# A change to a kernel

A Trainium2 kernel in raw Bass. Each change is traced through the code before it is run; then its result is given, and at the end why.

## The inputs

From the reference program:

~~~python
D_MODEL = 1024
BATCH = 1
SEQ = 512
DEPTH = 1
D_MIX = D_MODEL
SB_HEAD_DIM = 64
D_SB = D_MIX // 2
SB_HEADS = D_SB // SB_HEAD_DIM
BLOCK_Q = 128
D_LRU = D_MIX // 4
LRU_BLOCKS = 4
LRU_BLOCK = D_LRU // LRU_BLOCKS
LRU_CONV_WIDTH = 4
LRU_C = 8.0
D_CONF = D_MIX // 4
CONF_CONV_WIDTH = 31
D_IN = 3 * D_SB + 2 * D_LRU + 2 * D_CONF
N_GROUPS = 4
EXPERTS_PER_GROUP = 8
N_EXPERTS = N_GROUPS * EXPERTS_PER_GROUP
TOP_K_FINE = 2
D_EXPERT = D_MODEL // 2
MOE_BLOCK = 256
EPS = 1e-6
CTX_LEN = 256
GRID_W = 64
MIX_W = D_MODEL
F_W = MIX_W // 2
F_GROUPS = 4
F_GROUP_W = F_W // F_GROUPS
DN_W = MIX_W - F_W
DN_HEADS = 4
DK = DN_W // DN_HEADS
DV = DN_W // DN_HEADS
QK_W = DN_HEADS * DK
V_W = DN_HEADS * DV
CONV_CH = 2 * QK_W + V_W
W_IN = F_W + CONV_CH + V_W + 4 * DN_HEADS
CONV_K = 3
CHUNK = 64
N_EXPERTS_2 = N_GROUPS * EXPERTS_PER_GROUP
TOP_K = 2
D_EXPERT_2 = D_MODEL // 2
MOE_BLOCK_2 = 128
_drawn_inputs = setup_inputs
def setup_inputs(seed=0):
    out = dict(first_inputs(seed))
    for name, value in second_inputs(seed + 1).items():
        if name != "x":
            out[name + "_2"] = value
    return out
def setup_inputs(seed=0):
    import zlib
    import numpy as np
    out = dict(_drawn_inputs(seed))
    spreads = {}
    factors = {'lru_ba': 8.0,
     'lru_bx': 6.032,
     'conf_ln_b': 3.786,
     'conf_pw_b': 2.976,
     'ctx_2': 8.0,
     'c_ctx_2': 8.0,
     'b_mod_2': 6.599,
     'norm1_g_2': 8.0,
     'onorm_g_2': 8.0,
     'norm2_g_2': 8.0,
     'b_group_2': 8.0,
     'b_router_2': 8.0,
     'final_g_2': 2.84}
    for name, (base, spread) in spreads.items():
        noise = np.random.default_rng([zlib.crc32(name.encode()), seed]).standard_normal(out[name].shape)
        drawn = base * np.exp(spread * noise) if base else spread * noise
        out[name] = jnp.asarray(drawn.astype(out[name].dtype))
    for name, factor in factors.items():
        out[name] = (out[name] * factor).astype(out[name].dtype)
    return out
~~~

## The kernel

This version passes the check below. Parts that the changes do not touch are left out, as marked.

~~~python
from contextlib import ExitStack
import concourse.bass as bass
from concourse import mybir
ALU = mybir.AluOpType
ACT = mybir.ActivationFunctionType
F32 = mybir.dt.float32
I32 = mybir.dt.int32
U32 = mybir.dt.uint32
AX = mybir.AxisListType.X
P = 128
T = 512
D = 1024
KD = D // P
TT = T // P
HD = 64
NH = 8
CTX = 256
TC = CTX // P
NE = 32
NG = 4
EG = NE // NG
DE = 512
CAP = 64
NOV = 2 * T // CAP - 1
# ... lines 25 to 34 left out
NB = [len(b) for b in BLOCKS]
# ... lines 36 to 38 left out
NBLK = [n + NOV for n in NB]
# ... lines 40 to 42 left out
NOWHERE = 8192.0
# ... lines 44 to 46 left out
LN_EXP = "natural_log_exp_and_others"
RING = 6
NR = NG + NE
PARAMS = [
    ("g1", KD), ("gq", 1), ("gk", 1), ("lcw", 2 * CW), ("lcb", 2), ("lba", 2), ("lbx", 2), ("lam", 2),
# ... lines 52 to 60 stand in the diff
for _name, _width in PARAMS:
# ... lines 62 to 64 left out
class Banks:
    def __init__(self, banks, full, free):
        self.banks, self.full, self.free, self.names = banks, full, free, []
    def deal(self, pe, name):
        n = len(self.names)
        if n >= len(self.banks):
            pe.wait_ge(self.free, n - len(self.banks) + 1)
        self.names.append(name)
        return self.banks[n % len(self.banks)]
    def at(self, name):
        return self.names.index(name) + 1
    def bank(self, name):
        return self.banks[self.names.index(name) % len(self.banks)]
def build(nc, a, out):
    with ExitStack() as ctx:
# ... lines 80 to 82 left out
        def S(name):
            if name not in sems:
                sems[name] = ctx.enter_context(nc.semaphore(name))
            return sems[name]
# ... lines 87 to 89 left out
        arena = sb("arena", [P, 6 * UNIT])
        par = sb("par", [P, NPAR])
        mats = sb("mats", [P, len(MATS), P])
        rw = sb("rw", [P, 2, KD, NR])
# ... lines 94 to 102 left out
        M = {n: mats[:, i, :] for i, n in enumerate(MATS)}
        def pcol(name, j=0, w=1):
            c = PCOL[name][0] + j
            return par[:, c:c + w]
        def area(slot, at, n):
            o = slot * UNIT + at
            return arena[:, o:o + n]
        def chunks(ap, w):
            return ap.rearrange("p (c n) -> p c n", n=w)
        def bc(ap, axis, shape):
            return ap.unsqueeze(axis).to_broadcast(shape)
# ... lines 114 to 119 left out
        eps, one, gq8, lam8, lamt = small(1), small(1), small(1), small(2), small(4)
        ssq, rstd, cs = small(4), small(4), small(2 * KD)
        mAn, mBn, mAp, mBp = small(KD), small(KD), small(KD), small(KD)
        aX, aC = small(KD), small(KD)
        mc = chunks(small(8 * KD), KD)
        MC = ["x0", "x1", "x3", "x4", "x3p", "x4p", "c0", "c1"]
# ... lines 126 to 129 left out
        slots_any = smalli[0:CAP, 0:54]
        homes_any = smalli[:, 54:108]
# ... lines 132 to 136 left out
        V = Banks(psum[0:4], S("full_v"), S("free_v"))
        C = Banks(psum[4:8], S("full_s"), S("free_s"))
# ... lines 139 to 154 left out
        U_K, U_Q, U_V, U_FX, U_Z, U_DFT = range(U_F, U_F + 6)
# ... lines 156 to 161 left out
        def unit(u, rows=KD):
# ... lines 163 to 226 left out
        lr, li, lt_, la = (chunks(area(4, 1024 * i, 1024), T) for i in range(4))
# ... lines 228 to 234 stand in the diff
        sg = [area(5, 512 * i, 512) for i in range(2)]
# ... lines 236 to 239 left out
        def route(n, w=None):
            o = rt[0]
            rt[0] += n
            assert rt[0] <= 4096
            ap = area(5, o, n)
            return chunks(ap, w) if w else ap
        lg = route(TT * NR, NR)
# ... lines 247 to 265 stand in the diff
        hT0 = chunks(area(0, 0, 4096), T)
        wkc, wvc = (chunks(area(i, 0, 4096), 512) for i in (0, 2))
        hTc = chunks(area(3, 0, 2048), CTX)
# ... lines 269 to 293 left out
        y2f, y2o = chunks(area(2, 0, 2048), T), zT
# ... lines 295 to 306 left out
        AB = slot(U_V, 0, 4096).rearrange("p (s g n) -> p s g n", s=TT, g=4)
# ... lines 308 to 312 left out
        TORDER = (1, 2, 0, 3)
# ... lines 314 to 321 left out
        def hd(ap, h):
            return ap[:, P * h:P * h + P]
# ... lines 324 to 338 left out
        def _(pe):
# ... lines 340 to 344 left out
            def colsum(banks, name, mat, tiles, ready, val, n=T):
                b = banks.deal(pe, name)
                pe.wait_ge(S(ready), val)
# ... lines 348 to 350 left out
            def feature(banks, name, w, col, ap, n=T):
                b = banks.deal(pe, name)
                for k in range(KD):
# ... lines 354 to 373 stand in the diff
                    mm = pe.matmul(hd(b, h), lhs(h) if callable(lhs) else hd(lhs, h),
                                   rhs(h) if callable(rhs) else hd(rhs, h), start=True, stop=True)
# ... lines 376 to 378 left out
            def context():
# ... lines 380 to 385 left out
                for k in range(KD):
                    r = 64 * (k % 2)
                    mm = pe.matmul(b[r:r + 16, 0:CTX], gw[:, k, :], hTc[:, k, :], start=(k < 2), stop=(k >= KD - 2),
                                   skip_group_check=True)
# ... lines 390 to 641 left out
            for h in range(NH):
# ... lines 643 to 645 left out
                if h + 2 < NH:
# ... lines 647 to 657 stand in the diff
                        if last:
                            mm.then_inc(V.full, 1)
                    if n == 0:
                        pe.wait_ge(S("outA_ready"), 4)
                        for t in range(TT):
                            part(t, range(4, 8), False)
                            if t == 1:
                                pe.wait_ge(S("o_taken"), NH // 2)
                                colsum(C, "ss_a", M["ones"], [sqA[:, k, :] for k in range(4)], "sq_y", 8)
                        pe.wait_ge(S("outA_ready"), 8)
# ... lines 668 to 684 stand in the diff
# ... lines 685 to 689 left out
                def gate_up(n):
# ... lines 691 to 696 left out
                    for c in range(KD):
                        x = xTs[u][:, CAP * c:CAP * c + CAP]
                        pe.matmul(GU[0:CAP, :], x, wg_[:, c, :], start=(c == 0), stop=(c == KD - 1),
                                  skip_group_check=True)
# ... lines 701 to 748 left out
                with nc.tensor.Fori(0, (NOV + 1) // 2) as i:
                    for q in range(2):
                        with pe.If(n_over > i * 2 + q):
# ... lines 752 to 774 left out
                            for c in range(4):
                                x = hTs[0][:, CAP * c:CAP * c + CAP]
                                pe.matmul(Y[0:CAP, :], x, wd_[:, c, 0:512], start=(c == 0), stop=(c == 3),
                                          skip_group_check=True)
                                mm = pe.matmul(Y[CAP:2 * CAP, :], x, wd_[:, c, 512:1024], start=(c == 0),
                                               stop=(c == 3), skip_group_check=True)
# ... lines 781 to 798 stand in the diff
                                       start=(s == 0), stop=(s == TT - 1))
                mm.then_inc(V.full, 1)
                if m:
# ... lines 802 to 808 left out
                    for i, name in enumerate(("rbase", "rcap")):
                        pe.matmul(b[:, NE * i:NE * i + NE], pcol(name)[0:NE].to_broadcast([NE, P]),
                                  of_rank[0:NE, 0:NE], start=True, stop=True)
# ... lines 812 to 821 stand in the diff
# ... lines 822 to 833 left out
            for k in range(KD):
# ... lines 835 to 840 stand in the diff
# ... lines 841 to 991 left out
# ... lines 992 to 1013 stand in the diff
        def _(sp):
# ... lines 1015 to 1030 left out
            def load_held(j):
                sp.dma_start(held[j], expert_weights[1][j][HELD]).then_inc(S("ctx_w"), 16)
# ... lines 1033 to 1068 left out
            sp.dma_start(x_tok, a["x"].rearrange("(t p) d -> p t d", p=P)).then_inc(S("x_again"), 16)
            def experts(m):
                load_e(m, 4)
# ... lines 1072 to 1088 stand in the diff
                expert = {}
                for off in range(6, len(STREAM[m])):
                    j, p = STREAM[m][off]
                    if m and j == 0:
                        expert[p] = sp.value_load(ordt[0:1, RANK[p]:RANK[p] + 1], min_val=0, max_val=NE - 1)
                    load_e(m, off, expert.get(p))
                beyond_y = S(f"beyond_y{m}")
                sp.wait_ge(S("routed"), m + 1)
                n_over = sp.value_load(ovt[0:1, NOV:NOV + 1], min_val=0, max_val=NOV)
                with nc.sync.Fori(0, (NOV + 1) // 2) as i:
                    for q in range(2):
                        with sp.If(n_over > i * 2 + q):
                            settle(sp, beyond_y, i * 2 + (q + 1))
                            e = sp.value_load(ovt[0:1, bass.ds(i * 2 + q, 1)], min_val=0, max_val=NE - 1)
                            for j, w in enumerate(expert_weights[m]):
                                src = w[bass.ds(e, 1)].rearrange("e p c n -> (e p) c n")
                                u = U_MOE[m] + len(STREAM[m]) + 3 * q + j
                                sp.dma_start(unit(u, src.shape[1]), src).then_inc(S(f"beyond_w{m}{q}"), 16)
                settle(sp, beyond_y, n_over + 2)
# ... lines 1108 to 1156 left out
            sp.dma_start(m5row, modd[0:1, 5 * D:6 * D].partition_broadcast(P)).then_inc(S("rows"), 16)
            sp.dma_start(b5row, a["bmod"][:, 5 * D:6 * D].partition_broadcast(P)).then_inc(S("rows"), 16)
            sp.dma_start(fgrow, a["fg"].partition_broadcast(P)).then_inc(S("rows"), 16)
# ... lines 1160 to 1163 left out
            sp.wait_ge(S("out1"), 16 * 2)
# ... lines 1165 to 1171 stand in the diff
                def gather(n):
# ... lines 1173 to 1185 left out
                        .then_inc(S(f"stored{u}"), 16)
# ... lines 1187 to 1194 stand in the diff
                n_over = pool.value_load(ovt[0:1, NOV:NOV + 1], min_val=0, max_val=NOV)
# ... lines 1196 to 1244 left out
        def _(act):
            def chain(ins):
                chained[0] += 1
                ins.then_inc(S("act_chain"), 1)
                act.wait_ge(S("act_chain"), chained[0])
            chained = [0]
            A = act.activation
            def take(name, banks=C):
                act.wait_ge(banks.full, banks.at(name))
                return banks.bank(name)
# ... lines 1255 to 1421 left out
            for h in range(NH):
# ... lines 1423 to 1426 left out
                for b, w in ((0, 512), (1, 512), (2, 256)):
                    A(wb[h % 2][:, 512 * b:512 * b + w], z[b][:, 0:w], ACT.Exp).then_inc(S("w_raw"), 1)
# ... lines 1429 to 1431 left out
                    squared(h // 2 - 2)
# ... lines 1433 to 1452 stand in the diff
                act.wait_ge(S("fine"), m + 1)
                A(ev, dv, ACT.Exp).then_inc(S("fine_exp"), 1)
                n0 = BASE[m]
                def take_y(n):
                    q = n % 2
                    act.wait_ge(S("y_done"), n0 + n + 1)
                    positive(act, S(f"stored{q}"), 16 * ((n0 + n) // 2))
                    A(ys[q], Y[:, :], ACT.Copy).then_inc(S("y_taken"), 1)
                def step(n, beside):
                    q = n % 2
                    act.wait_ge(S("gu_done"), n0 + n + 1)
                    positive(act, S("h_done"), n0 + n - 1)
                    A(sg[q][CAP:2 * CAP, :], GU[0:CAP, :], ACT.Silu).then_inc(S("silu_done"), 1)
                    next(beside, None)
                    if n:
                        take_y(n - 1)
                    act.wait_ge(S("ht_done"), n0 + n + 1)
                    A(hTs[q], HT[:, 0:4 * CAP], ACT.Copy).then_inc(S("hts_ready"), 1)
                beside = iter(()) if m else context()
                for n in range(NB[m]):
                    step(n, beside)
                    next(beside, None)
                take_y(NB[m] - 1)
                for _ in beside:
                    pass
                baton = S(f"beyond{m}")
                act.wait_ge(S("routed"), m + 1)
                act.wait_ge(S("stored0"), 16 * ((n0 + NB[m]) // 2))
                n_over = act.value_load(ovt[0:1, NOV:NOV + 1], min_val=0, max_val=NOV)
                with nc.scalar.Fori(0, NOV) as i:
                    with act.If(n_over > i):
                        act.wait_ge(baton, i * 8 + 20)
                        A(sg[0][CAP:2 * CAP, :], GU[0:CAP, :], ACT.Silu).then_inc(baton, 1)
                        act.wait_ge(baton, i * 8 + 23)
                        A(hTs[0], HT[:, 0:4 * CAP], ACT.Copy).then_inc(baton, 1)
# ... lines 1488 to 1496 stand in the diff
                if t < TT:
# ... lines 1498 to 1500 left out
                    A(rstd[:, t:t + 1], rstd[:, t:t + 1], ACT.Exp, scale=-0.5).then_inc(S("rms_ready"), 1)
                if t:
                    for half in range(2):
                        b = take(f"turnX{t - 1}{half}")
                        for j in range(4):
                            k = 4 * half + j
                            ins = A(hT0[:, k, P * (t - 1):P * t], hd(b, j), ACT.Identity, scale=aX[:, k:k + 1],
                                    bias=mc[:, MC.index("x0"), k:k + 1])
# ... lines 1509 to 1608 left out
# ... lines 1609 to 1616 stand in the diff
# ... lines 1617 to 1619 left out
                A(rstd[:, t:t + 1], ssq[:, t:t + 1], ACT.Sqrt, bias=eps, scale=1.0 / D).then_inc(S("rms4"), 1)
        @block.vector
        def _(dve):
            chained = [0]
            def chain(ins):
                chained[0] += 1
                ins.then_inc(S("dve_chain"), 1)
                dve.wait_ge(S("dve_chain"), chained[0])
            def take(name, banks=V):
                dve.wait_ge(banks.full, banks.at(name))
                return banks.bank(name)
            def own(name, banks=V):
                dve.wait_ge(banks.free, banks.at(name))
            def thin(name, n, sizes, buf):
                at = 0
                for i, size in enumerate(sizes):
                    b = take(f"{name}T{i}")
                    o = buf[0:n, at:at + size]
                    chain(CP(o, b[64:64 + n, 0:size]))
                    TTo(o, b[0:n, 0:size], o, ALU.add).then_inc(V.free, 1)
                    at += size
# ... lines 1641 to 1821 left out
            def qk_norm(n):
# ... lines 1823 to 1828 stand in the diff
            STT(lt_, lt_, -2.0, ld, ALU.mult, ALU.mult).then_inc(S("lru_q"), 1)
            TTo(li, li, xconv, ALU.mult)
            at = 0
            for n, more in enumerate((0, 5, 4, 5, 7, 7, 7, 7)):
                if n == 4:
                    modulation(0, 5)
                CP(qk[:, n, :], take(f"qk{n}")[:, :]).then_inc(V.free, 1)
# ... lines 1836 to 1888 left out
# ... lines 1889 to 1914 stand in the diff
                chain(TTo(oh, lc, bc(cm, 2, [P, TT, NG]), ALU.is_equal))
# ... lines 1916 to 1922 left out
                for t in range(TT):
# ... lines 1924 to 1932 stand in the diff
                TTo(dv, v8[:, :, 1], v8[:, :, 0], ALU.subtract).then_inc(S("fine"), 1)
# ... lines 1934 to 1938 left out
                io = bc(pcol("io32", 0, NE), 1, [P, TT, NE])
# ... lines 1940 to 1945 stand in the diff
# ... lines 1946 to 1958 left out
                if m:
# ... lines 1960 to 1970 left out
# ... lines 1971 to 1983 stand in the diff
# ... lines 1984 to 1995 left out
                TTo(m1, m1, sm, ALU.mult)
# ... lines 1997 to 2017 stand in the diff
# ... lines 2018 to 2026 left out
                def step(n):
                    q = n % 2
# ... lines 2029 to 2043 stand in the diff
# ... lines 2044 to 2054 left out
                with nc.vector.Fori(0, NOV) as i:
                    with dve.If(n_over > i):
# ... lines 2057 to 2063 left out
                        ins.then_inc(baton, 1)
# ... lines 2065 to 2078 stand in the diff
            CP(mBp, mc[:, MC.index("x3p"), :]).then_inc(S("gains"), 1)
            dve.wait_ge(S("gains"), 2)
# ... lines 2081 to 2083 left out
            for t in range(TT + 1):
                if t < TT:
                    dve.wait_ge(S(f"y_in{t}"), 16 + 32)
                    o = x_tok[:, t, :]
# ... lines 2088 to 2094 stand in the diff
                dve.wait_ge(S("root2"), i_ + 1)
                o = q2[:, n, :] if n < 4 else k2[:, n - 4, :]
                STT(o, co[i_ % 4], P ** -0.5 if n < 4 else 1.0, rootn[i_ % 2], ALU.mult, ALU.mult)\
# ... lines 2098 to 2103 stand in the diff
                    CP(gt[:, xs_], take("gates")[:, 0:16 * TT].rearrange("p (t n) -> p t n", n=16)).then_inc(V.free, 1)
# ... lines 2105 to 2107 left out
                    STT(gtot[:, xs_], gcum[:, xs_], -1.0, gcum[:, xs_], ALU.mult, ALU.min).then_inc(S("gate_neg"), 1)
                    dve.wait_ge(S("gate_ln"), 2)
                    chain(STT(gval[:, xs_], gcum[:, xs_], 0.0, gtot[:, xs_], ALU.max, ALU.add))
                    TTo(gval[:, xs_], gval[:, xs_], bc(nega, 1, [P, TT, 8]), ALU.mult).then_inc(S("gval"), 1)
# ... lines 2112 to 2262 left out
            for n in range(2):
                for i, t in enumerate(TORDER):
# ... lines 2265 to 2274 stand in the diff
                if t < TT:
# ... lines 2276 to 2299 left out
    return np.concatenate([np.broadcast_to(m[n], (P, P)).astype(np.float32) for n in MATS], axis=1)
# ... lines 2301 to 2314 left out
def kernel(**inputs):
# ... lines 2316 to 2324 left out
    def rows(v):
        return np.broadcast_to(v.reshape(1, -1), (P, v.size))
    def taps(w):
        return w.reshape(w.shape[0], -1, P).transpose(2, 1, 0).reshape(P, -1)
    parts = {
# ... lines 2330 to 2340 left out
        "dtb": rows(i["dt_bias_2"][0]), "alog": rows(i["a_log_2"][0]),
# ... lines 2342 to 2353 stand in the diff
    def down_rows(v):
        return np.concatenate([np.asarray(v, f32), np.zeros(P - len(v), f32)])[:, None]
    parts.update(keyr=rows(ahead), keyc=down_rows(ahead), iop=down_rows(by_e),
                 rbase=down_rows([CAP * FIRSTB[1][p] for p in at_rank]),
                 rcap=down_rows([CAP * (2 if p in TWICE_AT else 1) for p in at_rank]))
# ... lines 2359 to 2392 left out
~~~

## The check

Each version is built for the chip and then run in the instruction-level simulator with its race detector on. The run must end, and the outputs must be finite and agree with the reference within bounds. A version can fail by a data race, a semaphore race, a deadlock, NaN or inf, wrong values, a read of memory that it has not written, or a refusal by the build. The simulator fills memory that was never written with NaN and refuses most reads of bytes that still belong to an earlier tile.

## Change 1, to the kernel above

~~~diff
--- before.py
+++ after.py
@@ -52,9 +52,9 @@
     ("dww", 2 * FW), ("dwb", 2), ("lng", 2), ("lnb", 2), ("pwb", 2), ("gout", KD),
     ("g2n", KD), ("g2p", KD), ("h1n", KD), ("h2n", KD), ("h2p", KD), ("onorm", 1),
     ("cvec", 2 * KD), ("cw2", 12 * 9), ("rbias", NR), ("dtb", 8), ("alog", 8),
-    ("io32", NE), ("base0", NE), ("base1", NE), ("io4", NG), ("io15", NOV), ("bmc", 8 * KD), ("tokf", 2 * TT),
+    ("io32", NE), ("base0", NE), ("base1", NE), ("io4", NG), ("io15", NOV), ("bmc", 8 * KD), ("tokg", 2 * TT), ("toks", 2 * TT),
     ("io64", CAP), ("slot0", max(NBLK) + 1), ("keyr", NE), ("keyc", 1), ("iop", 1), ("rbase", 1), ("rcap", 1),
-    ("e16", 16), ("halfc", 1), ("gone", max(NBLK)),
+    ("e16", 16), ("halfc", 1),
 ]
 PCOL = {}
 NPAR = 0
@@ -228,7 +228,7 @@
         ld = chunks(area(5, 1024, 1024), T)
         x_tok = chunks(area(1, 0, 4096), D)
         xn_tok = chunks(area(2, 0, 4096), D)
-        hT3 = chunks(area(3, 0, 4096), T)
+        hT3 = chunks(area(4, 0, 4096), T)
         xg = [area(4, 1024 * i, 1024)[0:CAP] for i in range(2)]
         xTs = [area(4, 2048 + 512 * i, 512) for i in range(2)]
         hb = [area(4, 3072 + 512 * i, 512)[0:CAP] for i in range(2)]
@@ -247,19 +247,21 @@
         t16, oh, ex = route(16, NG), route(16, NG), route(16, NG)
         cm, mn, gi, wg = route(4), route(4), route(4), route(4)
         fs, v8, eidf, eid = route(32, EG), route(32, 8), route(8, 2), route(8, 2)
-        m1, m2, pick, rk, sm = (route(TT * NE, NE) for _ in range(5))
+        m1, m2, rk, sm = (route(TT * NE, NE) for _ in range(4))
+        pick_all = route(TT * NE)
+        pick = chunks(pick_all, NE)
         cnt, nov, ove, b1 = route(NE), route(NE), route(NE), route(NE)
         by_rank, of_rank, bc_row, key = (area(4, 2560 + 64 * i, 64) for i in range(4))
         dv, ev, den, s12 = route(4), route(4), route(4), route(8)
         ovf = route(16)
         fm = area(4, 0, NE * TT).rearrange("p (t g e) -> p t g e", t=TT, g=NG)
-        at_block = [chunks(area(4, 1024, 2 * TT * (n + 1)), n + 1) for n in NBLK]
-        in_block = [chunks(area(4, 1536, 2 * TT * n), n) for n in NBLK]
+        at_block = [chunks(area(4, 3072, 2 * TT * (n + 1)), n + 1) for n in NBLK]
+        from_block = [chunks(area(4, 1536, 2 * TT * (n + 1)), n + 1) for n in NBLK]
+        over = area(4, 256, NE * (T // CAP - 1)).rearrange("p (e j) -> p e j", e=NE)
         in_place = chunks(area(4, 2048, 2 * TT * CAP), CAP)
         place = route(2 * TT)
-        vacant, folded = (route(max(NBLK)) for _ in range(2))
-        logitsT = area(4, 3072, T)
-        ovc = area(4, 512, NOV * NE)[0:1].rearrange("p (i e) -> p i e", e=NE)
+        steps_ = route(max(NBLK))
+        ovc = area(4, 3520, NOV * NE)[0:1].rearrange("p (i e) -> p i e", e=NE)
         yg = [[area(2 - 2 * (t // 2), 2048 * (t % 2) + 1024 * k, 1024) for k in range(2)] for t in range(TT)]
         m5row, fgrow, b5row = area(3, 0, D), area(3, D, D), area(4, 0, D)
         fin = [area(3, 2048 + D * i, D) for i in range(2)]
@@ -354,20 +356,6 @@
                     mm = pe.matmul(b[:, 0:n], w[:, k, col:col + P], ap[:, k, :],
                                    start=(k == 0), stop=(k == KD - 1))
                 mm.then_inc(banks.full, 1)
-            def thin(name, n, w, sources, buf):
-                for i, (h, size) in enumerate(sources):
-                    b = V.deal(pe, f"{name}T{i}")
-                    for k in range(KD):
-                        r = 64 * (k % 2)
-                        mm = pe.matmul(b[r:r + n, 0:size], w[:, k, :], h[:, k, :], start=(k < 2), stop=(k >= KD - 2),
-                                       skip_group_check=True)
-                    mm.then_inc(V.full, 1)
-                b = V.deal(pe, name)
-                pe.wait_ge(V.free, V.at(f"{name}T{len(sources) - 1}"))
-                for t in range(sum(size for _, size in sources) // P):
-                    mm = pe.matmul(b[:, n * t:n * t + n], buf[0:n, P * t:P * t + P], M["ident"][0:n, 0:n],
-                                   start=True, stop=True)
-                mm.then_inc(V.full, 1)
             def four(banks, name, si, lhs, rhs):
                 b = banks.deal(pe, f"{name}{si}")
                 for h in range(4):
@@ -647,11 +635,42 @@
                     scores(h + 2)
             values(NH - 1)
             pe.wait_ge(S("w_raw"), 3 * NH)
+            def turn_tile(m, t):
+                pe.wait_ge(V.free, V.at(f"out{'AB'[m]}1{t}"))
+                for half in range(2):
+                    b = C.deal(pe, f"turn{m}{t}{half}")
+                    for j in range(4):
+                        k = 4 * half + j
+                        mm = pe.transpose(hd(b, j), x_tok[:, t, P * k:P * k + P], M["ident"])
+                    mm.then_inc(C.full, 1)
+            def logit_tile(m, t):
+                b = V.deal(pe, f"logits{m}{t}")
+                pe.wait_ge(C.free, C.at(f"turn{m}{t}1"))
+                for k in range(KD):
+                    mm = pe.matmul(b[:, 0:NR], hT3[:, k, P * t:P * t + P], rw[:, m, k, :], start=(k == 0),
+                                   stop=(k == KD - 1))
+                mm.then_inc(V.full, 1)
+            def with_tokens(m, order, part):
+                t0, t1, t2, t3 = order
+                part(t0)
+                part(t1)
+                turn_tile(m, t0)
+                part(t2)
+                turn_tile(m, t1)
+                logit_tile(m, t0)
+                turn_tile(m, t2)
+                part(t3)
+                logit_tile(m, t1)
+                turn_tile(m, t3)
+                logit_tile(m, t2)
+                logit_tile(m, t3)
             def project():
                 for n in range(2):
                     w = use(U_OUT + n)
-                    banks = [V.deal(pe, f"outA{n}{t}") for t in range(TT)]
+                    banks = [None if n else V.deal(pe, f"outA0{t}") for t in range(TT)]
                     def part(t, ks, last):
+                        if n:
+                            banks[t] = V.deal(pe, f"outA1{t}")
                         for k in ks:
                             mm = pe.matmul(banks[t][:, :], yT(k)[:, P * t:P * t + P], w[:, k, :],
                                            start=(k == 4), stop=(last and k == ks[-1]), skip_group_check=True)
@@ -668,17 +687,9 @@
                         for t in range(TT):
                             part(t, range(4), True)
                     else:
-                        for t in range(TT):
-                            part(t, (4, 5, 6, 7, 0, 1, 2, 3), True)
+                        with_tokens(0, range(TT), lambda t: part(t, (4, 5, 6, 7, 0, 1, 2, 3), True))
                     used(U_OUT + n, V, f"outA{n}{TT - 1}")
             project()
-            def turn(tag, ready):
-                pe.wait_ge(S(ready), TT)
-                for k in range(KD):
-                    b = C.deal(pe, f"{tag}{k}")
-                    for t in range(TT):
-                        mm = pe.transpose(b[:, P * t:P * t + P], xn_tok[:, t, P * k:P * k + P], M["ident"])
-                    mm.then_inc(C.full, 1)
             def experts(m):
                 n0, last = BASE[m], NB[m] - 1
                 def turn_x(n):
@@ -781,18 +792,12 @@
                             mm.then_inc(beyond_y, 1)
                             settle(pe, baton, at + 9)
             def moe(m):
-                turn(f"turn{m}_", f"xn{m}")
-                pe.wait_ge(C.free, C.at(f"turn{m}_{KD - 1}"))
-                thin(f"logits{m}", NR, rw[:, m], [(hT3, T)], logitsT)
                 b = V.deal(pe, f"rank{m}")
                 pe.wait_ge(S("picked"), m + 1)
-                for t in range(TT):
-                    for s in range(t + 1):
-                        pe.matmul(b[:, NE * t:NE * t + NE], M["lt"] if s == t else M["ones"], pick[:, s, :],
-                                  start=(s == 0), stop=(s == t))
+                pe.matmul(b[:, 0:NE * TT], M["lt"], pick_all, start=True, stop=False, skip_group_check=True)
                 for s in range(TT):
-                    mm = pe.matmul(b[:, NE * TT:NE * TT + NE], M["ones"], pick[:, s, :],
-                                   start=(s == 0), stop=(s == TT - 1))
+                    mm = pe.matmul(b[:, NE * (s + 1):NE * TT + NE], M["ones"], pick_all[:, 0:NE * (TT - s)], start=False,
+                                   stop=(s == TT - 1), skip_group_check=True)
                 if m:
                     for s in range(TT):
                         mm = pe.matmul(b[0:NE, NE * TT + NE:NE * TT + NE + 1], pick[:, s, :], M["ones"][:, 0:1],
@@ -812,10 +817,16 @@
                     pe.matmul(b[0:1, 2 * NE:3 * NE], pcol("iop")[0:NE], of_rank[0:NE, NE:2 * NE],
                               start=True, stop=True).then_inc(V.full, 1)
                 b = V.deal(pe, f"slots{m}")
-                pe.wait_ge(S("placed"), m + 1)
+                pe.wait_ge(S("placed"), 2 * m + 1)
+                for c in range(2 * TT):
+                    mm = pe.matmul(b[0:CAP, 0:NBLK[m] + 1], in_place[:, c, :], from_block[m][:, c, :],
+                                   start=(c == 0), stop=(c == 2 * TT - 1))
+                mm.then_inc(V.full, 1)
+                b = V.deal(pe, f"spots{m}")
+                pe.wait_ge(S("placed"), 2 * m + 2)
                 for c in range(2 * TT):
                     for r in (0, CAP):
-                        mm = pe.matmul(b[r:r + CAP, 0:NBLK[m]], in_place[:, c, :], in_block[m][:, c, :],
+                        mm = pe.matmul(b[r:r + CAP, 0:NBLK[m] + 1], in_place[:, c, :], at_block[m][:, c, :],
                                        start=(c == 0), stop=(c == 2 * TT - 1), skip_group_check=True)
                 mm.then_inc(V.full, 1)
                 experts(m)
@@ -835,6 +846,12 @@
                 r = 64 * (k % 2)
                 mm = pe.matmul(b[r:r + 16, :], gw[:, k, :], hT0[:, k, :], start=(k < 2), stop=(k >= KD - 2),
                                skip_group_check=True)
+            mm.then_inc(V.full, 1)
+            b = V.deal(pe, "shift")
+            pe.wait_ge(S("gains"), 2)
+            for k in range(KD):
+                mm = pe.matmul(b[:, 0:NR], mBn[:, k:k + 1].to_broadcast([P, P]), rw[:, 1, k, :], start=(k == 0),
+                               stop=(k == KD - 1))
             mm.then_inc(V.full, 1)
             def gate_columns():
                 b = V.deal(pe, "gates")
@@ -992,22 +1009,27 @@
             turn_o(1)
             for n in range(2):
                 w = use(U_OUT2 + n)
-                banks = {t: V.deal(pe, f"outB{n}{t}") for t in TORDER}
+                banks = {t: None if n else V.deal(pe, f"outB0{t}") for t in TORDER}
+                def part(t, ks):
+                    if n:
+                        banks[t] = V.deal(pe, f"outB1{t}")
+                    for k in ks:
+                        y = y2f[:, k, P * t:P * t + P] if k < 4 else y2o[:, k - 4, P * t:P * t + P]
+                        mm = pe.matmul(banks[t][:, :], y, w[:, k, :], start=(k == 0), stop=(k == KD - 1),
+                                       skip_group_check=True)
+                    if ks[-1] == KD - 1:
+                        mm.then_inc(V.full, 1)
                 if n == 0:
                     pe.wait_ge(V.free, V.at("dft3"))
-                for t in TORDER:
-                    for k in range(4):
-                        pe.matmul(banks[t][:, :], y2f[:, k, P * t:P * t + P], w[:, k, :], start=(k == 0), stop=False,
-                                  skip_group_check=True)
-                if n == 0:
+                    for t in TORDER:
+                        part(t, range(4))
                     turn_o(2)
                     turn_o(3)
-                for i, t in enumerate(TORDER):
-                    pe.wait_ge(S("outB_ready"), i + 1)
-                    for k in range(4):
-                        mm = pe.matmul(banks[t][:, :], y2o[:, k, P * t:P * t + P], w[:, 4 + k, :], start=False,
-                                       stop=(k == 3), skip_group_check=True)
-                    mm.then_inc(V.full, 1)
+                    for i, t in enumerate(TORDER):
+                        pe.wait_ge(S("outB_ready"), i + 1)
+                        part(t, range(4, KD))
+                else:
+                    with_tokens(1, TORDER, lambda t: part(t, range(KD)))
                 used(U_OUT2 + n, V, f"outB{n}{TORDER[-1]}")
             moe(1)
         @block.sync
@@ -1072,17 +1094,19 @@
                 load_e(m, 5)
                 if m == 0:
                     sp.dma_start(wkc, cols(a["w_in_2"], 2)).then_inc(S("ctx_w"), 16)
-                for t in range(TT):
-                    sp.wait_ge(S(f"xn{m}"), t + 1)
+                if m == 0:
+                    sp.wait_ge(V.full, V.at(f"outA1{TT - 1}"))
+                    sp.dma_start(hTc, a["ctxT"].rearrange("(c p) t -> p c t", p=P)).then_inc(S("ctx_in"), 16)
+                else:
+                    sp.wait_ge(V.free, V.at(f"outB1{TORDER[-1]}"))
+                    load_held(1)
+                for i, t in enumerate(TORDER if m else range(TT)):
+                    sp.wait_ge(S(f"xn{m}"), i + 1)
                     sp.dma_start(xnd[m][P * t:P * t + P, :], xn_tok[:, t, :]).then_inc(S("xn_out"), 16)
                 if m == 0:
-                    sp.wait_ge(V.full, V.at("logits0T0"))
-                    sp.dma_start(hTc, a["ctxT"].rearrange("(c p) t -> p c t", p=P)).then_inc(S("ctx_in"), 16)
                     sp.wait_ge(S("xn_out"), 16 * TT)
                     sp.dma_start(wvc, cols(a["w_in_2"], 3)).then_inc(S("ctx_w"), 16)
                 if m:
-                    sp.wait_ge(V.full, V.at("logits1T0"))
-                    load_held(1)
                     sp.wait_ge(S("xn_out"), 16 * TT * 2)
                     load_held(2)
                     sp.wait_ge(S("ordered"), 1)
@@ -1165,7 +1189,7 @@
         @block.gpsimd
         def _(pool):
             def experts(m):
-                pool.wait_ge(S("homes_in"), m + 1)
+                pool.wait_ge(V.free, V.at(f"slots{m}"))
                 pool.wait_ge(S("xn_out"), 16 * TT * (m + 1))
                 n0 = BASE[m]
                 halves = yd[m].rearrange("r (h n) -> (r h) n", h=2)
@@ -1187,8 +1211,8 @@
                 for n in range(NB[m] + 4):
                     if n < NB[m]:
                         gather(n)
-                    if n == 0:
-                        pool.wait_ge(V.free, V.at(f"slots{m}"))
+                    if n == 4:
+                        pool.wait_ge(V.free, V.at(f"spots{m}"))
                     if n >= 4:
                         scatter(n - 4)
                 baton = S(f"beyond{m}")
@@ -1433,20 +1457,16 @@
             squared(2)
             squared(3)
             take_root("ss_a", root_a, 512)
-            def norm_tok(ready, squares=xn_tok):
-                for t in range(TT):
-                    ready(t)
-                    ins = A(squares[:, t, :], x_tok[:, t, :], ACT.Square, accum_out=ssq[:, t:t + 1])
-                    chain(ins)
-                A(rstd, ssq, ACT.Sqrt, bias=eps, scale=1.0 / D).then_inc(S("rms_ready"), 1)
-            def turned(tag, dst, gain, shift):
-                for k in range(KD):
-                    b = take(f"{tag}{k}")
-                    if shift is None:
-                        A(dst[:, k, :], b[:, :], ACT.Copy, scale=gain[:, k:k + 1]).then_inc(C.free, 1)
-                    else:
-                        A(dst[:, k, :], b[:, :], ACT.Identity, scale=gain[:, k:k + 1],
-                          bias=shift[:, k:k + 1]).then_inc(C.free, 1)
+            def tokens(m, order):
+                act.preload_act_table_set(LN_EXP)
+                for t in order:
+                    act.wait_ge(V.free, V.at(f"out{'AB'[m]}1{t}"))
+                    chain(A(xn_tok[:, t, :], x_tok[:, t, :], ACT.Square, accum_out=ssq[:, t:t + 1]))
+                    for half in range(2):
+                        A(hT3[:, 4 * half:4 * half + 4, P * t:P * t + P], chunks(take(f"turn{m}{t}{half}")[:, :], P),
+                          ACT.Copy).then_inc(C.free, 1)
+                    chain(A(rstd[:, t:t + 1], ssq[:, t:t + 1], ACT.Ln, bias=eps, scale=1.0 / D))
+                    A(rstd[:, t:t + 1], rstd[:, t:t + 1], ACT.Exp, scale=-0.5).then_inc(S("rms_ready"), 1)
             def experts(m):
                 act.wait_ge(S("coarse"), m + 1)
                 A(ex, ex, ACT.Exp).then_inc(S("coarse_exp"), 1)
@@ -1488,9 +1508,7 @@
                         act.wait_ge(S(f"beyond_y{m}"), i + 3)
                         A(ys[0], Y[:, :], ACT.Copy).then_inc(baton, 1)
                         settle(act, S(f"beyond_st{m}"), (i + 1) * 16)
-            norm_tok(lambda t: act.wait_ge(V.free, V.at(f"outA1{t}")))
-            act.wait_ge(S("gains"), 1)
-            turned("turn0_", hT3, mAn, None)
+            tokens(0, range(TT))
             experts(0)
             act.preload_act_table_set(LN_EXP)
             for t in range(TT + 1):
@@ -1609,8 +1627,7 @@
             o_root(3)
             o_turned(2)
             o_turned(3)
-            norm_tok(lambda t: act.wait_ge(V.free, V.at(f"outB1{TORDER[-1]}")))
-            turned("turn1_", hT3, mAn, mBn)
+            tokens(1, TORDER)
             experts(1)
             for t in range(TT):
                 act.wait_ge(S("x4_ready"), t + 1)
@@ -1823,6 +1840,8 @@
                 dve.wait_ge(C.free, C.at(f"ss_qk{n}"))
                 STT(qk[:, n, :], qk[:, n, :], gq8 if n < 4 else pcol("gk"), root[:, n % 2, :], ALU.mult, ALU.mult)\
                     .then_inc(S("qk_ready"), 1)
+            dve.wait_ge(S("parts1"), 16 * 4)
+            TTo(rw[:, 0], rw[:, 0], bc(pcol("g2n", 0, KD), 2, [P, KD, NR]), ALU.mult)
             dve.wait_ge(S("lru_ta"), 2)
             chain(TS(ld, lt_, -1.0, 1.0, ALU.mult, ALU.add))
             chain(dve.reciprocal(ld, ld))
@@ -1889,26 +1908,38 @@
             taken(3)
             dve.wait_ge(C.free, C.at("ss_a"))
             y_norm(root_a, range(4))
+            CP(mAp, pcol("g2p", 0, KD)).then_inc(S("gains"), 1)
+            dve.wait_ge(S("mod_cols"), 16 * 8)
+            chain(TTo(mc, mc, chunks(pcol("bmc", 0, 8 * KD), KD), ALU.add))
+            for name, o in (("x1", aX), ("c1", aC)):
+                STT(o, mc[:, MC.index(name), :], 1.0, pcol("h1n", 0, KD), ALU.add, ALU.mult)
+            def normed(m, order, i):
+                dve.wait_ge(S("rms_ready"), 2 * TT * m + i + 1)
+                t = order[i]
+                TS(xn_tok[:, t, :], x_tok[:, t, :], rstd[:, t:t + 1], None, ALU.mult).then_inc(S(f"xn{m}"), 1)
+            def logit(m, order, i):
+                t = order[i]
+                b = take(f"logits{m}{t}")
+                dve.wait_ge(S("rms_ready"), 2 * TT * m + i + 1)
+                if m:
+                    STT(lg[:, t, :], b[:, 0:NR], rstd[:, t:t + 1], pcol("rbias", 0, NR), ALU.mult, ALU.add)\
+                        .then_inc(V.free, 1)
+                else:
+                    TS(lg[:, t, :], b[:, 0:NR], rstd[:, t:t + 1], None, ALU.mult).then_inc(V.free, 1)
             dve.wait_ge(S("x_again"), 16)
             for n in range(2):
                 for t in range(TT):
                     o = x_tok[:, t, 512 * n:512 * n + 512]
+                    if n and t == TT - 1:
+                        logit(0, range(TT), 0)
                     TTo(o, take(f"outA{n}{t}")[:, :], o, ALU.add).then_inc(V.free, 1)
-            def norm_tok(i, m):
-                dve.wait_ge(S("rms_ready"), i)
-                chain(dve.reciprocal(rstd, rstd))
-                for t in range(TT):
-                    TS(xn_tok[:, t, :], x_tok[:, t, :], rstd[:, t:t + 1], None, ALU.mult).then_inc(S(f"xn{m}"), 1)
-            def experts(m):
+                    if n and t:
+                        normed(0, range(TT), t - 1)
+            def experts(m, order):
                 gain, shift = mAp, (mBp if m else None)
-                thin(f"logits{m}", NR, [T], logitsT)
-                b = take(f"logits{m}")
-                L3 = b[:, 0:TT * NR].rearrange("p (t n) -> p t n", n=NR)
-                if m:
-                    TTo(lg, L3, bc(pcol("rbias", 0, NR), 1, [P, TT, NR]), ALU.add).then_inc(V.free, 1)
-                else:
-                    CP(lg, L3).then_inc(V.free, 1)
-                own(f"logits{m}")
+                for i in range(1, TT):
+                    logit(m, order, i)
+                own(f"logits{m}{order[-1]}")
                 lc = lg[:, :, 0:NG]
                 chain(dve.tensor_reduce(cm, lc, AX, ALU.max))
                 TTo(ex, lc, bc(cm, 2, [P, TT, NG]), ALU.subtract).then_inc(S("coarse"), 1)
@@ -1924,9 +1955,7 @@
                     ins = TTo(fm[:, t], lg[:, t, NG:NR].rearrange("p (g e) -> p g e", g=NG),
                               bc(oh[:, t, :], 2, [P, NG, EG]), ALU.mult)
                 chain(ins)
-                for t in range(TT):
-                    ins = dve.tensor_reduce(fs[:, t, :], fm[:, t].rearrange("p g e -> p e g"), AX, ALU.add)
-                chain(ins)
+                chain(dve.tensor_reduce(fs, fm.rearrange("p t g e -> p t e g"), AX, ALU.add))
                 for t in range(TT):
                     ins = dve.max(out=v8[:, t, :], in_=fs[:, t, :])
                 chain(ins)
@@ -1940,6 +1969,7 @@
                 TTo(m1, io, bc(eid[:, :, 0], 2, [P, TT, NE]), ALU.is_equal)
                 chain(TTo(m2, io, bc(eid[:, :, 1], 2, [P, TT, NE]), ALU.is_equal))
                 TTo(pick, m1, m2, ALU.add).then_inc(S("picked"), 1)
+                normed(m, order, TT - 1)
                 dve.wait_ge(S("fine_exp"), m + 1)
                 chain(TS(den, ev, 1.0, None, ALU.add))
                 chain(dve.reciprocal(den, den))
@@ -1971,13 +2001,10 @@
                     dve.sem_inc(V.free, 1)
                     home = bc_row[:, 0:NE]
                     chain(TTo(key[:, 0:NE], cnt, bc_row[:, NE:2 * NE], ALU.subtract))
-                    chain(TS(nov, key[:, 0:NE], 0.0, None, ALU.is_gt))
-                    for j in range(1, T // CAP - 1):
-                        chain(STT(nov, key[:, 0:NE], float(CAP * j), nov, ALU.is_gt, ALU.add))
-                else:
-                    chain(TS(nov, cnt, float(CAP), None, ALU.is_gt))
-                    for j in range(2, T // CAP):
-                        chain(STT(nov, cnt, float(CAP * j), nov, ALU.is_gt, ALU.add))
+                many = key[:, 0:NE] if m else cnt
+                o3 = [P, NE, T // CAP - 1]
+                chain(TTo(over, bc(many, 2, o3), bc(pcol("slot0", 1 - m, T // CAP - 1), 1, o3), ALU.is_gt))
+                chain(dve.tensor_reduce(nov, over, AX, ALU.add))
                 chain(dve.tensor_tensor_scan(out=ove, data0=M["ones"][:, 0:NE], data1=nov, initial=0.0,
                                              op0=ALU.mult, op1=ALU.add))
                 chain(TTo(b1, ove, nov, ALU.subtract))
@@ -1997,21 +2024,31 @@
                 chain(TTo(m2, m2, sm, ALU.mult))
                 dve.tensor_reduce(s12[:, 0:TT], m1, AX, ALU.add)
                 chain(dve.tensor_reduce(s12[:, TT:2 * TT], m2, AX, ALU.add))
-                nblk, at_, in_ = NBLK[m], at_block[m], in_block[m]
+                nblk, at_, from_ = NBLK[m], at_block[m], from_block[m]
                 at3 = [P, 2 * TT, nblk + 1]
                 chain(TTo(at_, bc(s12, 2, at3), bc(pcol("slot0", 0, nblk + 1), 1, at3), ALU.is_ge))
                 dve.tensor_reduce(place, at_, AX, ALU.add)
-                chain(TTo(in_, at_[:, :, 0:nblk], at_[:, :, 1:nblk + 1], ALU.subtract))
-                TTo(in_, in_, bc(pcol("tokf", 0, 2 * TT), 2, [P, 2 * TT, nblk]), ALU.mult)
+                chain(TTo(from_, at_, bc(pcol("tokg", 0, 2 * TT), 2, at3), ALU.mult))
                 chain(STT(place, place, -float(CAP), s12, ALU.mult, ALU.add))
                 TTo(in_place, bc(pcol("io64", 0, CAP), 1, [P, 2 * TT, CAP]), bc(place, 2, [P, 2 * TT, CAP]), ALU.is_equal)\
                     .then_inc(S("placed"), 1)
+                TTo(at_, at_, bc(pcol("toks", 0, 2 * TT), 2, at3), ALU.mult).then_inc(S("placed"), 1)
+                b = take(f"slots{m}")
+                step_ = steps_[:, 0:nblk]
+                chain(CP(step_[0:CAP], b[0:CAP, 0:nblk]))
+                chain(TTo(step_[0:CAP], step_[0:CAP], b[0:CAP, 1:nblk + 1], ALU.subtract))
+                TS(slots_any[:, 0:2], step_[0:CAP, 0:2], NOWHERE, T - 1.0, ALU.add, ALU.min)
+                TS(slots_any[:, 2:nblk], step_[0:CAP, 2:nblk], NOWHERE, None, ALU.add).then_inc(V.free, 1)
                 chain(TTo(ovc, bc(ove[0:1], 1, [1, NOV, NE]), bc(pcol("io15", 0, NOV)[0:1], 2, [1, NOV, NE]), ALU.is_le))
                 chain(dve.tensor_reduce(ovf[0:1, 0:NOV], ovc, AX, ALU.add))
                 CP(ovf[0:1, NOV:NOV + 1], ove[0:1, NE - 1:NE])
                 chain(TS(ovf[0:1, 0:NOV], ovf[0:1, 0:NOV], float(NE - 1), None, ALU.min))
                 CP(ovt, ovf[0:1, 0:NOV + 1]).then_inc(S("routed"), 1)
                 dve.sem_inc(S(f"beyond{m}"), 17)
+                b = take(f"spots{m}")
+                chain(CP(step_, b[:, 0:nblk]))
+                chain(TTo(step_, step_, b[:, 1:nblk + 1], ALU.subtract))
+                TS(homes_any[:, 0:nblk], step_, 2.0, pcol("halfc"), ALU.mult, ALU.add).then_inc(V.free, 1)
                 n0 = BASE[m]
                 def affine_x(n):
                     q = n % 2
@@ -2029,15 +2066,6 @@
                     dve.wait_ge(S("silu_done"), n0 + n + 1)
                     positive(dve, S("ht_done"), n0 + n - 1)
                     TTo(hb[q], sg[q][CAP:2 * CAP, :], GU[CAP:2 * CAP, :], ALU.mult).then_inc(S("h_done"), 1)
-                b = take(f"slots{m}")[:, 0:nblk]
-                e_, w_ = vacant[:, 0:nblk], folded[:, 0:nblk]
-                STT(e_, b, 0.5, pcol("gone", 0, nblk), ALU.is_lt, ALU.mult)
-                chain(TS(w_, b, T + 0.5, -float(T), ALU.is_gt, ALU.mult))
-                chain(STT(w_, w_, -1.0, e_, ALU.add, ALU.add))
-                TTo(slots_any[:, 0:nblk], w_[0:CAP], b[0:CAP], ALU.add).then_inc(S("homes_in"), 1)
-                chain(TS(e_, b, 0.5, NOWHERE, ALU.is_lt, ALU.mult))
-                chain(STT(e_, b, 2.0, e_, ALU.mult, ALU.add))
-                TS(homes_any[:, 0:nblk], e_, pcol("halfc"), None, ALU.add).then_inc(V.free, 1)
                 dve.wait_ge(S("gains"), 1 + 2 * m)
                 affine_x(0)
                 beside = iter(()) if m else context()
@@ -2065,14 +2093,7 @@
                         dve.wait_ge(baton, i * 8 + 21)
                         TTo(hb[0], sg[0][CAP:2 * CAP, :], GU[CAP:2 * CAP, :], ALU.mult).then_inc(baton, 1)
                         settle(dve, baton, i * 8 + 25)
-            norm_tok(1, 0)
-            CP(mAp, pcol("g2p", 0, KD))
-            CP(mAn, pcol("g2n", 0, KD)).then_inc(S("gains"), 1)
-            dve.wait_ge(S("mod_cols"), 16 * 8)
-            chain(TTo(mc, mc, chunks(pcol("bmc", 0, 8 * KD), KD), ALU.add))
-            for name, o in (("x1", aX), ("c1", aC)):
-                STT(o, mc[:, MC.index(name), :], 1.0, pcol("h1n", 0, KD), ALU.add, ALU.mult)
-            experts(0)
+            experts(0, range(TT))
             for g, name, o in (("h2n", "x4", mAn), ("h2p", "x4p", mAp)):
                 STT(o, mc[:, MC.index(name), :], 1.0, pcol(g, 0, KD), ALU.add, ALU.mult)
             CP(mBn, mc[:, MC.index("x3"), :])
@@ -2088,7 +2109,7 @@
                     chain(STT(o, yg2[t][0], w12[:, t:t + 1], o, ALU.mult, ALU.add))
                     STT(o, yg2[t][1], w12[:, TT + t:TT + t + 1], o, ALU.mult, ALU.add).then_inc(S("x2_ready"), 1)
                 if t:
-                    dve.wait_ge(S("rms_ready"), 1 + t)
+                    dve.wait_ge(S("rms_ready"), TT + t)
                     TS(xn2[:, t - 1, :], x_tok[:, t - 1, :], rstd[:, t - 1:t], None, ALU.mult).then_inc(S("xn2"), 1)
             def norm2(n):
                 i_ = QKV.index(n)
@@ -2098,6 +2119,8 @@
                     .then_inc(S("norm2x"), 1)
             xs_ = slice(TC, TC + TT)
             thin("gates", 16, [T], gatesT)
+            TTo(pcol("rbias", 0, NR), take("shift")[:, 0:NR], pcol("rbias", 0, NR), ALU.add).then_inc(V.free, 1)
+            TTo(rw[:, 1], rw[:, 1], bc(mAn, 2, [P, KD, NR]), ALU.mult)
             for i in range(12):
                 n = QKV[i]
                 if i == 1:
@@ -2265,10 +2288,12 @@
                     o = x_tok[:, t, 512 * n:512 * n + 512]
                     chain(TTo(mixt[i % 2], take(f"outB{n}{t}")[:, :], g2row[:, 512 * n:512 * n + 512], ALU.mult))
                     TTo(o, mixt[i % 2], o, ALU.add).then_inc(V.free, 1)
-            own(f"outB1{TORDER[-1]}")
-            norm_tok(2 + TT, 1)
+                    if n and i:
+                        normed(1, TORDER, i - 1)
+                    if n and i == TT - 2:
+                        logit(1, TORDER, 0)
             dve.sem_inc(S("gains"), 1)
-            experts(1)
+            experts(1, TORDER)
             dve.wait_ge(S("rows"), 48)
             chain(TTo(m5row, m5row, b5row, ALU.add))
             for t in range(TT + 1):
@@ -2342,12 +2367,12 @@
         "io32": rows(np.arange(NE, dtype=f32)), "base0": rows(CAP * np.arange(NE, dtype=f32)),
         "base1": rows(CAP * (NE - 1 - np.arange(NE, dtype=f32))), "io4": rows(np.arange(NG, dtype=f32)),
         "io15": rows(np.arange(NOV, dtype=f32)),
-        "tokf": np.arange(1, 2 * T + 1, dtype=f32).reshape(2 * TT, P).T, "slot0": rows(CAP * np.arange(max(NBLK) + 1, dtype=f32)),
+        "tokg": np.tile(np.arange(T, dtype=f32).reshape(TT, P), (2, 1)).T - NOWHERE,
+        "toks": np.arange(2 * T, dtype=f32).reshape(2 * TT, P).T - NOWHERE, "slot0": rows(CAP * np.arange(max(NBLK) + 1, dtype=f32)),
         "io64": rows(np.arange(CAP, dtype=f32) - CAP),
     }
     parts["e16"] = np.tile(np.eye(16, dtype=f32), (8, 1))
-    parts["halfc"] = np.repeat(np.array([-2.0, -1.0], f32), CAP)[:, None]
-    parts["gone"] = rows(np.array([1.0, 1.0] + [NOWHERE] * (max(NBLK) - 2), f32))
+    parts["halfc"] = np.repeat(np.array([0.0, 1.0], f32), CAP)[:, None] + 2 * NOWHERE
     by_e = np.arange(NE, dtype=f32)
     ahead = np.where(by_e < FIXED, 65536.0 * (FIXED - by_e), -by_e).astype(f32)
     at_rank = [RANK.index(r) for r in range(NE)]
~~~

### Trace

1. Hunks in order.
 - PARAMS: `tokf`, `gone` go; `tokg`, `toks` come.
 - `hT3` moves from area 3 to area 4; `x_tok` stays in area 1 and `xn_tok` in area 2.
 - Routing buffers: `pick_all`, `at_block`, `from_block`, `over`, `steps_`, `ovc` are re-placed in areas 4 and 5.
 - PE: `thin` and `turn` go. `turn_tile`, `logit_tile`, `with_tokens` come; the n=1 out-projections deal banks tile by tile. Rank matmuls are merged, `slots`/`spots` split, `shift` added.
 - SP: the waits for `hTc` and `load_held(1)` change, and the `xn_out` stores follow the new order.
 - Pool: `homes_in` becomes V.free of `slots`/`spots`.
 - ACT: `norm_tok` and `turned` become `tokens(m, order)`, which waits tile by tile.
 - DVE: `rw` is scaled in place; `normed` and `logit` are interleaved; slot arithmetic is reworked; `rms_ready` counts change.
 - Host: the tables for `tokg`, `toks`, `halfc`.

2. Bank order for m=0. PE deals V as outA10, outA11, outA12, logits00, outA13, logits01, logits02, logits03: part(t2) and `logit_tile(m, t0)` both come before part(t3). DVE takes outA10, 11, 12, then `logit(0, range(TT), 0)` at t=3 before outA13, then logits 1 to 3 in `experts`. The orders agree, so the count on V.free names the right bank. For m=1 DVE takes outB11, outB12, logits11 (at `i == TT - 2`, after the add of i=2)... PE deals outB11, outB12, outB10, logits11, outB13. DVE's i=2 is t=0, then the logit, then t=3; this also agrees.

3. Is there a cycle among PE, ACT and DVE in that section? `turn_tile(m,t0)` waits for V.free of out..1t0, which DVE gives after its add. ACT's `take(turn..)` follows, then Ln, Exp and `rms_ready`. `logit_tile` waits C.free of `turn{m}{t}1`, which ACT gives. DVE's `normed(t-1)` waits for `rms_ready` t, which needs turn tile t-1. For t=3, `normed(2)` runs after outA13's add; part(t3) stands behind `turn_tile(m, t2)`, which needs outA12 free. For t=2, `normed(1)` needs turn tile 1, issued after part(t2), which needs a V bank only. C has four banks and each turn uses two, freed by ACT in the same order. No cycle.

4. `rms_ready` counts. tokens(0) gives 1 to 4. The middle loop's Exp gives 5 to 8, and DVE waits `TT + t`, 5 for t=1. tokens(1) gives 9 onward, and `2 * TT * m + i + 1` is 9 for i=0. These agree.

5. Rank matmul. The first, `M["lt"]` with start=True, writes columns 0 to 127 and clears the bank's written bits. For s=0 the next covers columns 32 to 159 with pick columns 0 to 127. Columns 128 to 159 have clear bits, so they are overwritten, and the rest add. For s=3 columns 128 to 159 take pick 0 to 31. Tile t thus sums earlier tiles, and the total sums all four. The Trainium skill's PSUM page states this overwrite-or-add rule, so the sums hold.

6. Slot arithmetic. With `tokg` equal to token minus 8192, the difference of adjacent `from_block` sums for a block gives token - 8192, or 0 for a vacant place. Adding NOWHERE gives the token, or 8192 when vacant; the first two blocks are clamped to 511. `homes` is 2*(i-8192)+16384+half, that is 2i+half, or a value of 16384 and above when vacant. All consistent.

7. Area 4 for routing. `hT3` covers all of area 4, and `fm` at 0 is written only after `own(f"logits{m}{order[-1]}")`, which follows all four logit matmuls. `over` at 256 has 32*7=224 columns. That closes the routing overlay. The earlier tenants of area 4 (`lr`, `li`, `lt_`, `la` among them) end in lines left out.

8. Area 2, the target of ACT's squares. `xn_tok = chunks(area(2, 0, 4096), D)` puts token t at columns 1024t to 1024t+1023. The line `y2f, y2o = chunks(area(2, 0, 2048), T), zT` puts the four feature chunks of the second mixer's output at columns 512k to 512k+511 of the same area. So xn_tok[:,1,:] is y2f chunks 2 and 3, and xn_tok[:,0,:] is chunks 0 and 1. Does any PE read of y2f remain when the first square is written for m=1?

9. The old ACT line was `norm_tok(lambda t: act.wait_ge(V.free, V.at(f"outB1{TORDER[-1]}")))`, so all squares followed the last out-projection of n=1, the last reader of y2f. The new line is `act.wait_ge(V.free, V.at(f"out{'AB'[m]}1{t}"))`, with t from TORDER = (1, 2, 0, 3). On the first trip t=1, and ACT passes once DVE has added tile outB11. Then `A(xn_tok[:, t, :], x_tok[:, t, :], ACT.Square, ...)` writes columns 1024 to 2047 of area 2.

10. PE at that moment. `with_tokens(1, TORDER, lambda t: part(t, range(KD)))` issues part(1), part(2), turn_tile(1), part(0), turn_tile(2), logit(1), turn_tile(0), part(3). Each part reads `y2f[:, k, P * t:P * t + P]` for k below 4. `turn_tile(1)` waits on the same V.free value as ACT's first square, so part(0) cannot start before the square's wait is met. part(0) reads chunk 2 at columns 1024 to 1151 and chunk 3 at 1536 to 1663, exactly where the square writes. part(3) reads 1408 to 1535 and 1920 to 2047. Nothing orders ACT's write after part(0): PE waits for no later ACT increment before it, and ACT waits for nothing from part(0) or part(3).

11. Could some other wait hold the square? In `tokens` only `act.preload_act_table_set(LN_EXP)` precedes the loop, and ACT's earlier `o_turned(3)` precedes the n=1 matmuls. No wait names outB10 or outB13 before the first square. DVE's `normed(1, TORDER, 0)` also writes xn_tok[:,1,:], after outB12's add and while part(0) and part(3) are pending. By part(3), `turn_tile(2)` and `logit_tile(1)` have needed ACT's copies, so part(3) reads squares or normalized values in place of features: values are wrong as well as unordered.

12. The same question for m=0: where yT(k) lies is in lines left out, so it stays open. `hTc` into area 3 waits for V.full of outA13. `shift` is dealt after the gate logits and taken after `thin("gates")`, in order, and `mBn.to_broadcast` as a stationary operand has the form of the existing `pcol("rbase")` one.

13. Weighing. The bank orders, counts and slot arithmetic close. The overlay of xn_tok on y2f does not: moving the wait from the last tile to each tile freed ACT to write area 2 during the second projection. The race detector should meet the unordered ACT write and PE read of area 2 first; the wrong values behind it would only show at the comparison. The forecast is a data race.

Verdict before the run: it fails with a data race (chance of passing: 6 in 100).

### Result

The version failed with a data race.

~~~text
RaceCondition: Single-core race (core 0)
WRITE(arena) without proper synchronization with prior op READ(arena) which is PE instruction #3356, but this WRITE is only synchronized with PE instructions through #3353.
Prior Instruction I-4562 :  PE Matmult out=[dt.float32@bank3_set:[[512, 128], [1, 512]]] in=[dt.float32@ring_set+21504:[[24576, 128], [1, 512]], dt.float32@arena_set+9472:[[24576, 128], [1, 128]]] start_tensor_calc=False stop_tensor_calc=False tile_size=(128, 128) tile_position=(0, 0) 
Current Instruction I-9715 : ACT Activation wait:S[free_v]>=135 out=[dt.float32@arena_set+9216:[[24576, 128], [1, 1024]], dt.float32@smallf_set+10:[[740, 128], [1, 1]]] in=[dt.float32@arena_set+5120:[[24576, 128], [1, 1024]], 0, 1, 0] func=ActivationFunctionType.Square  update:S[act_chain]++1
~~~

## Trying a fix

Steps 9 to 11 found this fault. ACT I-9715 writes arena 9216, the square of token tile 1. PE #3356 reads 9472, y2f chunk 2 for part(2). Squares need space off y2f; `normed` for m=1 must follow all four projection tiles.

~~~diff
--- before.py
+++ after.py
@@ -1462,5 +1462,6 @@
                 for t in order:
                     act.wait_ge(V.free, V.at(f"out{'AB'[m]}1{t}"))
-                    chain(A(xn_tok[:, t, :], x_tok[:, t, :], ACT.Square, accum_out=ssq[:, t:t + 1]))
+                    chain(A(hT3[:, :, P * t:P * t + P], chunks(x_tok[:, t, :], P), ACT.Square,
+                            accum_out=ssq[:, t:t + 1]))
                     for half in range(2):
                         A(hT3[:, 4 * half:4 * half + 4, P * t:P * t + P], chunks(take(f"turn{m}{t}{half}")[:, :], P),
@@ -2289,8 +2290,8 @@
                     chain(TTo(mixt[i % 2], take(f"outB{n}{t}")[:, :], g2row[:, 512 * n:512 * n + 512], ALU.mult))
                     TTo(o, mixt[i % 2], o, ALU.add).then_inc(V.free, 1)
-                    if n and i:
-                        normed(1, TORDER, i - 1)
                     if n and i == TT - 2:
                         logit(1, TORDER, 0)
+            for i in range(TT - 1):
+                normed(1, TORDER, i)
             dve.sem_inc(S("gains"), 1)
             experts(1, TORDER)
~~~

Squares now fill the tile's own hT3 columns, which the chained ACT copies then replace before PE reads them. DVE normalizes for m=1 only after taking outB13, so every y2f read has ended, and no PE or ACT wait in `with_tokens` or `tokens` needs those writes. The risks are the accumulated sum over a two-level free pattern and unseen tenants of area 4, whose columns the turned copies would already claim. Passing is more likely than not. Chance of passing: 72 in 100.

The patched version passed the check.

The run confirms that squares inside `hT3` columns and the later `normed` calls remove the race, on the simulator and not on a chip. It is a cure, but no run tested either hunk alone. It takes two m=1 `normed` calls, those of tiles 1 and 2, out from between the adds; the call for tile 0 stood after the last add already. "must follow all four projection tiles" is too wide: `xn_tok[:, 2, :]` covers columns 2048 to 3071, outside `y2f`. m=0's squares moved too, although no message named them. The copies of the try are not themselves chained: the square is, and the copies stand after its wait.

## Why change 1 failed

The rule is that a write to `arena` must be ordered after another engine's earlier read of the same bytes. The passing kernel met it for m=1 by waiting for `V.at(f"outB1{TORDER[-1]}")` on ACT and taking outB13 on DVE before any m=1 write to `xn_tok`.

A chip would be harmed: the Trainium skill's architecture page orders engines only by semaphores. By the code `part(3)` follows `logit_tile(1)`, whose `C.free` wait comes after the square, so it would read overwritten features.

The race of `normed` on tile 1 is read from the code; no message shows it. `normed` of tile 0 already ran after the add of outB13, so it had no such race; the square of tile 0 waits only for outB10 and is not ordered after `part(3)`.

The trace in hindsight. Steps 8 to 11 decided it: the overlay, and the wait shortened to one tile. Step 10 tested only `part(0)` and `part(3)`; the reported read is that of `part(2)`, columns 1280 to 1407, which step 10 left out although it stands ahead of `turn_tile(1)`.

Step 2 leaves outB10 out of its list "DVE takes outB11, outB12, logits11", although its parenthesis and its next sentences place it: the code takes outB11, outB12, outB10, logits11, outB13. Step 11 is false where it has `turn_tile(2)` need ACT's copies of tile 1: with four C banks, two to a turn, that wait first falls on `turn_tile(0)`; `logit_tile(1)` carries the step's conclusion.

Step 11's second writer, `normed` of tile 1, runs in the patched version only after the last outB1 add. Step 12's doubt about m=0 and step 7's about earlier tenants of area 4 rested on left-out lines. The patched version keeps m=0's interleaved `normed` and puts both squares and copies in area 4, and it passed, which settles both for the simulator. m=0's squares in `xn_tok` are no longer part of it; the failing run reported no race on them before it stopped.

To carry over. When a wait on the last tile becomes a wait per tile, list every buffer that shares the written columns and check that the write is still ordered, by the new wait or by another, after the last read of those columns, including reads by later tiles that fall within them.
